# A change to a kernel

A Trainium2 kernel in Tile. Each change is traced through the code before it is run; then its result is given, and at the end why.

## The inputs

From the reference program:

~~~python
D_MODEL = 1024
BATCH = 1
SEQ = 256
DEPTH = 2
HGRN_HEADS = 8
HGRN_EXPAND = 128
HGRN_VDIM = 128
HGRN_KEY_WIDTH = HGRN_HEADS * HGRN_EXPAND
HGRN_VAL_WIDTH = HGRN_HEADS * HGRN_VDIM
HGRN_SCALE = HGRN_EXPAND ** -0.5
CHUNK = 64
F_MIN = 1e-6
CONV_CH = D_MODEL
CONV_K = 3
D_FF = 2816
N_EXPERTS = 8
TOP_K = 2
EPS = 1e-6
N_DENSE = (DEPTH + 1) // 2
N_MOE = DEPTH // 2
IN_SPLITS = (HGRN_KEY_WIDTH, HGRN_KEY_WIDTH, HGRN_VAL_WIDTH, HGRN_VAL_WIDTH,
             CONV_CH, CONV_CH, CONV_CH, D_MODEL, D_MODEL)
IN_WIDTH = sum(IN_SPLITS)
kernel_name = "hgrn2_shortconv_gated_merge_moe"
_drawn_inputs = setup_inputs
def setup_inputs(seed: int = 0) -> dict:
    key = jax.random.key(seed)
    ks = jax.random.split(key, 20)
    nrm = lambda k, shape, fan_in: jax.random.normal(k, shape, jnp.float32) * (fan_in ** -0.5)
    gain = lambda k, shape: 1.0 + 0.05 * jax.random.normal(k, shape, jnp.float32)
    return {
        "x": jax.random.normal(ks[0], (BATCH, SEQ, D_MODEL), jnp.float32),
        "w_in": nrm(ks[1], (DEPTH, D_MODEL, IN_WIDTH), D_MODEL),
        "lower_bounds": 0.1 * jax.random.normal(ks[2], (DEPTH, HGRN_KEY_WIDTH), jnp.float32),
        "hgrn_norm_w": gain(ks[3], (DEPTH, HGRN_VDIM)),
        "conv_w": nrm(ks[4], (DEPTH, CONV_K, CONV_CH), CONV_K),
        "w_proj_hgrn": nrm(ks[5], (DEPTH, HGRN_VAL_WIDTH, D_MODEL), HGRN_VAL_WIDTH),
        "w_proj_conv": nrm(ks[6], (DEPTH, CONV_CH, D_MODEL), CONV_CH),
        "w_out": nrm(ks[7], (DEPTH, D_MODEL, D_MODEL), D_MODEL),
        "norm_mix": gain(ks[8], (DEPTH, D_MODEL)),
        "norm_ffn": gain(ks[9], (DEPTH, D_MODEL)),
        "dense_w1": nrm(ks[10], (N_DENSE, D_MODEL, D_FF), D_MODEL),
        "dense_w3": nrm(ks[11], (N_DENSE, D_MODEL, D_FF), D_MODEL),
        "dense_w2": nrm(ks[12], (N_DENSE, D_FF, D_MODEL), D_FF),
        "router_w": nrm(ks[13], (N_MOE, D_MODEL, N_EXPERTS), D_MODEL),
        "expert_w1": nrm(ks[14], (N_MOE, N_EXPERTS, D_MODEL, D_FF), D_MODEL),
        "expert_w3": nrm(ks[15], (N_MOE, N_EXPERTS, D_MODEL, D_FF), D_MODEL),
        "expert_w2": nrm(ks[16], (N_MOE, N_EXPERTS, D_FF, D_MODEL), D_FF),
        "final_norm": gain(ks[17], (D_MODEL,)),
    }
def setup_inputs(seed=0):
    import zlib
    import numpy as np
    out = dict(_drawn_inputs(seed))
    spreads = {}
    factors = {'lower_bounds': 4.987}
    for name, (base, spread) in spreads.items():
        noise = np.random.default_rng([zlib.crc32(name.encode()), seed]).standard_normal(out[name].shape)
        drawn = base * np.exp(spread * noise) if base else spread * noise
        out[name] = __import__('jax').numpy.asarray(drawn.astype(out[name].dtype))
    for name, factor in factors.items():
        out[name] = (out[name] * factor).astype(out[name].dtype)
    return out
~~~

## The kernel

This version passes the check below. Parts that the changes do not touch are left out, as marked.

~~~python
from collections import deque
from contextlib import ExitStack, nullcontext
import concourse.bass as bass
import concourse.tile as tile
from concourse import mybir
from concourse._compat import with_exitstack
from concourse.masks import make_identity
F32 = mybir.dt.float32
F32R = mybir.dt.float32r
I32 = mybir.dt.int32
AF = mybir.ActivationFunctionType
ALU = mybir.AluOpType
AX = mybir.AxisListType
D = 1024
KT = D // 128
S = 256
TT = S // 128
H = 8
NL = 2
FF = 2816
NE = 8
EPS = 1e-6
# ... lines 23 to 28 stand in the diff
                 dense_w2, router_w, expert_w1, expert_w3, expert_w2, final_norm, out):
    nc = tc.nc
    PS = bass.MemoryType.PSUM
    consts = ctx.enter_context(tc.tile_pool(name="consts", bufs=1))
    raws = ctx.enter_context(tc.tile_pool(name="raws", bufs=4))
    his = ctx.enter_context(tc.tile_pool(name="his", bufs=3))
    los = ctx.enter_context(tc.tile_pool(name="los", bufs=2))
    big = ctx.enter_context(tc.tile_pool(name="big", bufs=1))
    small = ctx.enter_context(tc.tile_pool(name="small", bufs=2))
    psum = ctx.enter_context(tc.tile_pool(name="psum", bufs=2, space=PS))
    def bc_row(ap1d, n):
        return bass.AP(tensor=ap1d.tensor, offset=ap1d.offset, ap=[[0, 128], [1, n]])
    def split(src, hi, lo):
        nc.scalar.activation(hi, src, AF.Copy)
        nc.vector.tensor_tensor(lo, src, hi.bitcast(F32), op=ALU.subtract)
    ring = {"raw": deque([None] * 4), "lo": deque([None]), "fine": 0, "order": []}
    def more(*tags):
        ring["raw"].extend(tags)
    def less(*tags):
        for tag in tags:
            if tag in ring["raw"]:
                ring["raw"].remove(tag)
    def from_ring(kind, pool, shape, dt):
        tag = ring[kind][0]
        ring[kind].rotate(-1)
        if tag is None:
            return pool.tile(shape, dt, tag=kind, name="w" + kind)
        return big.tile(shape, dt, tag=tag, name="w" + kind)
    def wload(src2d, k0, nk, c0, ncol):
        ap = src2d[k0 * 128:(k0 + nk) * 128, c0:c0 + ncol].rearrange("(k p) c -> p k c", p=128)
        r = from_ring("raw", raws, [128, nk, ncol], F32)
        nc.sync.dma_start(r, ap)
        hi = his.tile([128, nk, ncol], F32R, tag="hi", name="whi")
        lo = from_ring("lo", los, [128, nk, ncol], F32R)
        order = ring["order"].pop(0) if ring["order"] else (None, None)
        step = 512 if ring["fine"] else nk * ncol
        ring["fine"] = max(ring["fine"] - 1, 0)
        rf, hf, lf = (a.rearrange("p k c -> p (k c)") for a in (r, hi, lo))
        for k in range(0, nk * ncol, step):
            ks = slice(k, k + step)
            with behind(order[0]):
                nc.scalar.activation(hf[:, ks], rf[:, ks], AF.Copy)
# ... lines 71 to 76 stand in the diff
        return [(None, None), (None, None), (None, d), (a, d)]
    beside = []
    def tick():
        while beside:
            try:
                next(beside[0])
                return
            except StopIteration:
                beside.pop(0)
    def flush(left=0):
        while len(beside) > left:
            tick()
    def mm_cols(src2d, c0, ncol, hh, hl, after={}):
        nct = ncol // 128
        ps = psum.tile([128, nct, S], F32, tag="mm", name="psb")
        nh = (KT * ncol + 2047) // 2048
        per = KT // nh
        for half in range(nh):
            wh, wl = wload(src2d, half * per, per, c0, ncol)
            for k in range(per):
                kt = half * per + k
                for ct in range(nct):
                    cs = slice(ct * 128, ct * 128 + 128)
                    first = kt == 0 and ct % 2 == 0
                    last = kt == KT - 1
                    o = ps[:, ct, :]
                    nc.tensor.matmul(o, wh[:, k, cs], hh[:, kt, :], start=first, stop=False,
                                     skip_group_check=True)
                    nc.tensor.matmul(o, wh[:, k, cs], hl[:, kt, :], start=False, stop=False,
                                     skip_group_check=True)
                    nc.tensor.matmul(o, wl[:, k, cs], hh[:, kt, :], start=False, stop=last,
                                     skip_group_check=True)
                for step in after.get(kt, ()):
                    step()
            tick()
        return ps
    def mm_toks(src2d, c0, hh, hl, after={}):
        ps = psum.tile([128, TT, 512], F32, tag="mm", name="psa")
        for half in range(2):
            wh, wl = wload(src2d, half * 4, 4, c0, 512)
            for k in range(4):
                kt = half * 4 + k
                for t in range(TT):
                    ts = slice(t * 128, t * 128 + 128)
                    o = ps[:, t, :]
                    nc.tensor.matmul(o, hh[:, kt, ts], wh[:, k, :], start=kt == 0, stop=False)
                    nc.tensor.matmul(o, hh[:, kt, ts], wl[:, k, :], start=False, stop=False)
                    nc.tensor.matmul(o, hl[:, kt, ts], wh[:, k, :], start=False, stop=kt == KT - 1)
                for step in after.get(kt, ()):
                    step()
            tick()
        return ps
    xt = consts.tile([128, TT, D], F32, name="xt")
    xsrc = x[0].rearrange("(t p) d -> p t d", p=128)
    prow = [consts.tile([n, 128], F32, name="prow") for n in (16, 80)]
    MIX, FFN_, CONV, LB, PEND = 0, 16, 32, 80, 96
    nc.scalar.dma_start(prow[0], norm_mix.rearrange("l (c p) -> (l c) p", p=128))
    nc.sync.dma_start(xt[:, 0, :], xsrc[:, 0, :])
    nc.sync.dma_start(xt[:, 1, :], xsrc[:, 1, :])
# ... lines 136 to 138 left out
    ident = consts.tile([128, 128], F32, name="ident")
    make_identity(nc, ident)
    mhalf = consts.tile([128, 2 * H], F32, name="mhalf")
    nc.vector.memset(mhalf, -0.5)
    msq = consts.tile([128, 2, TT], F32, name="msq")
    rstd = consts.tile([128, TT], F32, name="rstd")
    def square(t, dh, tag="st11"):
        cs = slice(dh * 512, dh * 512 + 512)
        nc.scalar.activation(big.tile([128, 512], F32, tag=tag, name="junk"), xt[:, t, cs], AF.Square, scale=1.0 / 32,
                             accum_out=msq[:, dh, t:t + 1])
    def make_rstd(ts=slice(0, TT)):
        r = rstd[:, ts]
        nc.vector.scalar_tensor_tensor(r, msq[:, 0, ts], EPS, msq[:, 1, ts], op0=ALU.add, op1=ALU.add)
        nc.gpsimd.tensor_tensor(r, r, mhalf[:, ts], op=ALU.pow)
    def big8(tag, shape, dt=F32):
        return big.tile(shape, dt, tag=tag, name=tag)
    pcol = consts.tile([128, PEND], F32, name="pcol")
    def params(i, c0, n):
        pcp = psum.tile([128, 512], F32, tag="mm", name="pcp")
        nc.tensor.transpose(pcp[:, 0:n], prow[i], ident[0:n, 0:n])
        nc.vector.tensor_copy(pcol[:, c0:c0 + n], pcp[:, 0:n])
    params(0, MIX, 16)
    def to_cols(src, tags):
        hh, hl = (big8(tag, [128, KT, S], F32R) for tag in tags)
        for j in range(KT // 2):
            ps = transposed(src, j)
            split(ps, hh[:, 2 * j:2 * j + 2, :], hl[:, 2 * j:2 * j + 2, :])
        return hh, hl
    def transposed(src, j):
        ps = psum.tile([128, 2, S], F32, tag="so"[j % 2], name="pst")
        for i in range(2):
            kt = 2 * j + i
            for t in range(TT):
                nc.tensor.transpose(ps[:, i, t * 128:t * 128 + 128], src[:, t, kt * 128:kt * 128 + 128], ident)
        return ps
    def scaled_split(src, wcol, hi, lo):
        nc.scalar.activation(hi, src, AF.Copy, scale=wcol)
        return nc.vector.scalar_tensor_tensor(lo, src, wcol, hi.bitcast(F32), op0=ALU.mult, op1=ALU.subtract)
    cur = {}
    def cols(w, half):
        if half == 0:
            cur["x"] = [big8(tag, [128, KT, S], F32R) for tag in ("hlA", "hlB")]
        hh, hl = cur["x"]
        for j in range(half * 2, half * 2 + 2):
            ps = transposed(xt, j)
            for i in range(2):
                kt = 2 * j + i
                scaled_split(ps[:, i, :], pcol[:, w + kt:w + kt + 1], hh[:, kt, :], hl[:, kt, :])
    rbc = consts.tile([128, S], F32, name="rbc")
    def make_rbc():
        make_rstd()
        dg = big.tile([128, S], F32, tag="st00", name="dg")
        for t in range(TT):
            nc.vector.tensor_scalar(dg[:, t * 128:t * 128 + 128], ident, rstd[:, t:t + 1], None, op0=ALU.mult)
        ps = psum.tile([128, S], F32, tag="o", name="prb")
        nc.tensor.matmul(ps, ones, dg, start=True, stop=True)
        nc.vector.tensor_copy(rbc, ps)
    def by_rbc(out, src):
        n = src.shape[1]
        return nc.vector.tensor_tensor(out, src, rbc[:, None, :].to_broadcast([128, n, S]), op=ALU.mult)
    ones = consts.tile([128, 128], F32, name="ones")
    nc.gpsimd.memset(ones, 1.0)
    cols(MIX, 0)
    cols(MIX, 1)
    lb = consts.tile([128, NL, H], F32, name="lb")
    om = consts.tile([128, NL, H], F32, name="om")
    def bounds():
        l0, l1 = pcol[:, LB:LB + 8], pcol[:, LB + 8:PEND]
        sm = consts.tile([128, 6, H], F32, name="sm")
        mx, e0, e1, sinv, s0, s1 = (sm[:, i, :] for i in range(6))
# ... lines 209 to 214 left out
        nc.vector.tensor_tensor(s0, e0, sinv, op=ALU.mult)
# ... lines 216 to 226 left out
    nc.gpsimd.affine_select(out=up, in_=up, pattern=[[1, 128]], compare_op=ALU.is_ge, fill=0.0,
                            base=-1, channel_multiplier=-1)
    iota = consts.tile([128, 128], F32, name="iota")
    nc.gpsimd.iota(iota, pattern=[[1, 128]], base=0, channel_multiplier=0,
                   allow_small_or_imprecise_dtypes=True)
# ... lines 232 to 249 left out
    def scores(fc, kk, qq, st):
        mul = lambda o, a, b: nc.vector.tensor_tensor(o, a, b, op=ALU.mult)
        rc = big8("bu", [128, 2, 1024])
        for g in range(2):
# ... lines 254 to 267 left out
            for t in range(TT):
                ts = slice(t * 128, t * 128 + 128)
                ps = psum.tile([128, 4, 128], F32, tag="s", name="psd")
                for i in range(4):
                    nc.tensor.matmul(ps[:, i, :], kk[g][:, i, ts], qq[g][:, i, ts], start=i == 0, stop=True,
                                     skip_group_check=True)
# ... lines 274 to 281 left out
            for m in levels:
                nb = 64 // m
                for t in range(TT):
# ... lines 285 to 287 left out
                    if m >= 32:
                        for b in range(nb):
                            rows = slice(2 * m * b, 2 * m * b + m)
                            for i in range(4):
                                nc.tensor.matmul(ps[rows, i, b, :], kk[g][:, i, t * 128 + 2 * m * b:t * 128 + 2 * m * b + m],
                                                 qv[:, i, b, m:2 * m], start=i == 0, stop=True,
                                                 skip_group_check=True)
                            nc.scalar.activation(sv[rows, :, b, m:2 * m], ps[rows, :, b, :], AF.Copy)
                        continue
                    for i in range(4):
                        nc.tensor.matmul(ps[:, i], kk[g][:, i, t * 128:t * 128 + 128],
                                         qv[:, i, :, m:2 * m], start=i == 0, stop=True,
                                         skip_group_check=True)
# ... lines 301 to 345 left out
    moe_ps, last = {}, {}
# ... lines 347 to 361 left out
        hc = big.tile([128, 4, 128], F32, tag=("st02", "st12")[t], name="hc")
        moe_ps["hc", t, half] = hc
        ps = psum.tile([128, 4, 128], F32, tag="s", name="pst")
# ... lines 365 to 369 left out
        for kt in range(half * 4, half * 4 + 4):
# ... lines 371 to 373 left out
        xw, hh, hl = (moe_ps[n] for n in ("xw", "hh", "hl"))
        cs = slice(half * 512, half * 512 + 512)
# ... lines 376 to 378 left out
        xw, hh, hl = (moe_ps[n] for n in ("xw", "hh", "hl"))
        cs = slice(half * 512, half * 512 + 512)
# ... lines 381 to 394 left out
        sel, posm, pp = (moe_ps[n][:, t] for n in ("sel", "posm", "pp"))
# ... lines 396 to 398 left out
        nc.vector.scalar_tensor_tensor(posm, pp, 1.0, sel, op0=ALU.add, op1=ALU.mult)
    def mixer(l):
        wi = w_in[l]
        hh, hl = cur["x"]
        ring["fine"] = 4
        def first():
# ... lines 405 to 414 left out
        fc, kk, qq = ([a[:, g] for g in range(2)] for a in (fall, kall, qall))
# ... lines 416 to 432 left out
        st = [[big.tile([128, 4, 128], F32, tag=f"st{g}{p}", name="st") for p in range(3)]
# ... lines 434 to 462 left out
        bu = big8("bu", [128, KT, S])
# ... lines 464 to 491 left out
        for g in range(2):
            ps = mm_cols(w_proj_conv[l], g * 512, 512, ych, ycl)
            gs = slice(g * 4, g * 4 + 4)
            nc.vector.tensor_tensor(sg[8][:, gs, :], sg[8][:, gs, :], ps, op=ALU.mult)
            if g == 0:
                flush()
                oh, ol = to_cols(on, ("hlA", "hlB"))
                if l % 2 == 1:
                    more("v", "tokA")
                    ring["lo"] = deque([None, None, "tokB"])
        mh, ml = (big8(tag, [128, KT, S], F32R) for tag in ("hlC", "hlD"))
        for g in range(2):
            ps = mm_cols(w_proj_hgrn[l], g * 512, 512, oh, ol)
            for i in range(2):
                gs = slice(g * 4 + i * 2, g * 4 + i * 2 + 2)
                nc.vector.tensor_tensor(sg[7][:, gs, :], sg[7][:, gs, :], ps[:, i * 2:i * 2 + 2, :], op=ALU.mult)
                nc.vector.tensor_tensor(sg[7][:, gs, :], sg[7][:, gs, :], sg[8][:, gs, :], op=ALU.add)
                split(sg[7][:, gs, :], mh[:, gs, :], ml[:, gs, :])
        if l % 2 == 1:
            more("sg8")
            route_start(l)
        for g in range(2):
            def done(t, src):
                cs = slice(g * 512, g * 512 + 512)
                nc.vector.tensor_tensor(xt[:, t, cs], xt[:, t, cs], src, op=ALU.add)
                if l % 2 == 1 and t == g == 1:
                    last["cols"] = route_cols(1, 1)
                    with behind(last["cols"]):
                        route_rows(1, 1)
                with behind(last.get("cols")):
                    square(t, g)
# ... lines 523 to 527 left out
            if l % 2 == 0:
                ps = mm_toks(w_out[l], 512, mh, ml, {3: [lambda: cols(FFN_ + 8 * l, 0)]})
# ... lines 530 to 532 left out
            psg = [psum.tile([128, 512], F32, tag="mm", name="psa") for _ in range(TT)]
            parts = [wload(w_out[l], 0, 4, 512, 512)]
            parts.append(wload(w_out[l], 4, 4, 512, 512))
            for t in range(TT):
                for kt in range(KT):
                    wh, wl = (a[:, kt % 4, :] for a in parts[kt // 4])
                    ts = slice(t * 128, t * 128 + 128)
                    o = psg[t]
                    nc.tensor.matmul(o, mh[:, kt, ts], wh, start=kt == 0, stop=False)
                    nc.tensor.matmul(o, mh[:, kt, ts], wl, start=False, stop=False)
                    nc.tensor.matmul(o, ml[:, kt, ts], wh, start=False, stop=kt == KT - 1)
                    for step, *args in PLAN.get(t * KT + kt, ()):
# ... lines 545 to 555 left out
    def dense(l):
        hh, hl = cur["x"]
        ring["fine"] = 4
        enter = {1: [lambda: cols(FFN_ + 8 * l, 1)], 5: [make_rbc]}
        j = l // 2
        pend = None
        ys = []
        def load(c0, n, d0, dn):
            return wload(dense_w2[j], c0 // 128, n // 128, d0, dn)
        def down(c0, n, ah, al, w, dh, cs):
            nt = n // 128
            for k in range(nt):
                for t in range(TT):
                    ts = slice(t * 128, t * 128 + 128)
                    o, wh, wl = ys[t * 2 + dh], w[0][:, k, cs], w[1][:, k, cs]
                    last = c0 + n == FF and k == nt - 1
                    nc.tensor.matmul(o, ah[:, k, ts], wh, start=c0 == 0 and k == 0, stop=False)
                    nc.tensor.matmul(o, ah[:, k, ts], wl, start=False, stop=False)
                    nc.tensor.matmul(o, al[:, k, ts], wh, start=False, stop=last)
        lo_, hi_ = slice(0, 512), slice(512, 1024)
        for ci, (c0, n) in enumerate(FCH):
            nt = n // 128
            pa = mm_cols(dense_w1[j], c0, n, hh, hl, enter if ci == 0 else {})
            sa = big8(("fc", "kk")[ci % 2], [128, nt, S])
            by_rbc(sa, pa)
            nc.scalar.activation(sa, sa, AF.Silu)
            pb = mm_cols(dense_w3[j], c0, n, hh, hl)
            nc.vector.tensor_tensor(sa, sa, pb, op=ALU.mult)
            ah = big8(("qq", "v")[ci % 2], [128, nt, S], F32R)
            al = big8(("bu", "sg7")[ci % 2], [128, nt, S], F32R)
            split(sa, ah, al)
            if ci == 0:
                ys = [psum.tile([128, 512], F32, tag="o" if i < 2 else "s", name="y") for i in range(4)]
            elif c0 + n < FF:
                for dh in range(2):
                    down(*pend, load(*pend[:2], dh * 512, 512), dh, lo_)
            else:
                def add(dh):
                    cs = (lo_, hi_)[dh]
                    for t in range(TT):
                        nc.vector.scalar_tensor_tensor(xt[:, t, cs], ys[t * 2 + dh], rstd[:, t:t + 1], xt[:, t, cs],
                                                       op0=ALU.mult, op1=ALU.add)
                    for t in range(TT):
                        square(t, dh)
                w0 = load(*pend[:2], 0, 512)
                w = load(c0, n, 0, 1024)
                down(*pend, w0, 0, lo_)
                down(c0, n, ah, al, w, 0, lo_)
                add(0)
                ring["lo"] = deque(["tokB"])
                w1 = load(*pend[:2], 512, 512)
                ring["lo"] = deque([None])
                down(*pend, w1, 1, lo_)
                cols(MIX + 8 * (l + 1), 0)
                down(c0, n, ah, al, w, 1, hi_)
                add(1)
            pend = (c0, n, ah, al)
    def finish():
        fin = big8("bu", [128, TT, D])
        osrc = out[0].rearrange("(t p) d -> p t d", p=128)
        for t in range(TT):
            make_rstd(slice(t, t + 1))
        for t in range(TT):
            for dh in range(2):
                cs = slice(dh * 512, dh * 512 + 512)
                nc.vector.scalar_tensor_tensor(fin[:, t, cs], xt[:, t, cs], rstd[:, t:t + 1], wbf[:, cs],
                                               op0=ALU.mult, op1=ALU.mult)
# ... lines 623 to 644 stand in the diff
                nc.vector.tensor_tensor(tmp, lg, s, op=ALU.mult)
                nc.vector.tensor_reduce(top[:, i, :], tmp, axis=AX.X, op=ALU.add)
            nc.vector.tensor_tensor(mx2, top[:, 0, :], top[:, 1, :], op=ALU.max)
            for i in range(2):
                nc.vector.tensor_tensor(top[:, i, :], top[:, i, :], mx2, op=ALU.subtract)
            nc.scalar.activation(top, top, AF.Exp)
            nc.vector.tensor_tensor(mx2, top[:, 0, :], top[:, 1, :], op=ALU.add)
            nc.vector.reciprocal(mx2, mx2)
            for i in range(2):
                nc.vector.tensor_tensor(top[:, i, :], top[:, i, :], mx2, op=ALU.mult)
            for t in range(TT):
                nc.vector.tensor_scalar(gates[:, t, :], s1[:, t, :], top[:, 0, t:t + 1], None, op0=ALU.mult)
                nc.vector.scalar_tensor_tensor(gates[:, t, :], s2[:, t, :], top[:, 1, t:t + 1], gates[:, t, :],
                                               op0=ALU.mult, op1=ALU.add)
        def late():
            nc.vector.tensor_scalar(s1, rank, 0.0, None, op0=ALU.is_equal)
            nc.vector.tensor_scalar(s2, rank, 1.0, None, op0=ALU.is_equal)
            make_gates()
            for t in range(TT):
# ... lines 664 to 857 stand in the diff
            dense(l)
        else:
            moe(l)
_INS = ['x', 'w_in', 'lower_bounds', 'hgrn_norm_w', 'conv_w', 'w_proj_hgrn', 'w_proj_conv', 'w_out',
        'norm_mix', 'norm_ffn', 'dense_w1', 'dense_w3', 'dense_w2', 'router_w', 'expert_w1',
        'expert_w3', 'expert_w2', 'final_norm']
_OUTS = [((1, 256, 1024), 'float32')]
def kernel(**inputs):
    import numpy as _np
    import concourse.bacc as _bacc
    import concourse.tile as _tile
    from concourse import mybir as _mybir
    from concourse.bass_utils import run_bass_kernel_spmd as _run
    nc = _bacc.Bacc("TRN2", target_bir_lowering=False, num_devices=1)
    arrays, args = {}, []
    for name in _INS:
        a = _np.ascontiguousarray(inputs[name])
        arrays[f"in_{name}_dram"] = a
        args.append(nc.dram_tensor(f"in_{name}_dram", a.shape, _mybir.dt.from_np(a.dtype), kind="ExternalInput").ap())
    for i, (shape, dtype) in enumerate(_OUTS):
        dt = _mybir.dt.from_np(_np.dtype(dtype))
        args.append(nc.dram_tensor(f"out_{i}_dram", shape, dt, kind="ExternalOutput").ap())
    with _tile.TileContext(nc) as tc:
        trunk_kernel(tc, *args)
    r = _run(nc, [arrays], core_ids=[0])
    got = tuple(r.results[0][f"out_{i}_dram"] for i in range(len(_OUTS)))
    return got[0]
~~~

## The check

Each version is built for the chip and then run in the instruction-level simulator with its race detector on. The run must end, and the outputs must be finite and agree with the reference within bounds. A version can fail by a data race, a semaphore race, a deadlock, NaN or inf, wrong values, a read of memory that it has not written, or a refusal by the build. The simulator fills memory that was never written with NaN and refuses most reads of bytes that still belong to an earlier tile. Tile gives a tile its slot at its first write; tiles of one tag take their slots in the order in which the code first writes them, while other ready work may be reordered; a deadlock over slots is found when the kernel is built.

## Change 1, to the kernel above

~~~diff
--- before.py
+++ after.py
@@ -23,6 +23,8 @@
 F_MIN = 1e-6
 QSCALE = 128 ** -0.5
 FCH = [(c, min(512, FF - c)) for c in range(0, FF, 512)]
+ECH = [(0, 1024), (1024, 1024), (2048, 768)]
+CAP = 96
 @with_exitstack
 def trunk_kernel(ctx: ExitStack, tc: tile.TileContext, x, w_in, lower_bounds, hgrn_norm_w, conv_w,
                  w_proj_hgrn, w_proj_conv, w_out, norm_mix, norm_ffn, dense_w1, dense_w3,
@@ -71,6 +73,10 @@
             with behind(order[1]):
                 nc.vector.tensor_tensor(lf[:, ks], rf[:, ks], hf[:, ks].bitcast(F32), op=ALU.subtract)
         return hi, lo
+    def wraw(src2d, k0, nk, c0, ncol):
+        r = from_ring("raw", raws, [128, nk, ncol], F32)
+        nc.sync.dma_start(r, src2d[k0 * 128:(k0 + nk) * 128, c0:c0 + ncol].rearrange("(k p) c -> p k c", p=128))
+        return r
     def behind(ins):
         return nullcontext() if ins is None else tc.issue_after(ins.ins)
     def ORDER(a, d):
@@ -623,22 +629,21 @@
                 nc.sync.dma_start(osrc[:, t, cs], fin[:, t, cs])
     def moe(l):
         j = l // 2
-        ring["fine"] = 4
         make_rstd()
-        less("bu", "kk")
-        more("hlC", "hlD")
+        rstdb = big.tile([128, TT, 128], F32, tag="st10", name="rstdb")
+        for t in range(TT):
+            nc.scalar.activation(rstdb[:, t, :], ones, AF.Copy, scale=rstd[:, t:t + 1])
+        less("kk")
+        more("kk", "tokB")
         hh, hl, lg, rank, sel, posm, pp = (moe_ps[n] for n in ("hh", "hl", "lg", "rank", "sel", "posm", "pp"))
         s1 = consts.tile([128, TT, NE], F32, name="sel1")
         s2 = consts.tile([128, TT, NE], F32, name="sel2")
-        rg = consts.tile([128, TT, NE, 2], F32, name="rg")
-        sc = consts.tile([128, NE, 2], F32, name="sc")
-        nc.vector.tensor_copy(rg[:, :, :, 0], rstd[:, :, None].to_broadcast([128, TT, NE]))
+        gates = consts.tile([128, TT, NE], F32, name="gates")
         cnt = consts.tile([128, 1], F32, name="cnt")
         cnti = consts.tile([128, 1], I32, name="cnti")
         tmp = consts.tile([128, TT, NE], F32, name="rtmp")
         top = consts.tile([128, 2, TT], F32, name="top")
         mx2 = consts.tile([128, TT], F32, name="mx2")
-        gates = rg[:, :, :, 1]
         def make_gates():
             nc.vector.tensor_tensor(lg, lg, rstd[:, :, None].to_broadcast([128, TT, NE]), op=ALU.mult)
             for i, s in enumerate((s1, s2)):
@@ -664,194 +669,194 @@
                 nc.tensor.matmul(pp[:, 2, :], ones, sel[:, t, :], start=False, stop=t == 1, skip_group_check=True)
             nc.vector.tensor_reduce(cnt, pp[:, 2, :], axis=AX.X, op=ALU.max)
             nc.vector.tensor_copy(cnti, cnt)
+        PW = CAP + NE * CAP + 64
+        P2 = big8("sg7", [128, TT, PW], F32R)
+        P = [P2[:, t] for t in range(TT)]
+        nc.gpsimd.memset(P2[:, :, 0:CAP].bitcast(F32), 0.0)
+        nc.gpsimd.memset(P2[:, :, 3 * CAP:3 * CAP + 64].bitcast(F32), 0.0)
+        nc.gpsimd.memset(P2[:, :, CAP + NE * CAP:PW].bitcast(F32), 0.0)
+        PT2 = big8("hlC", [128, 2, 4, S], F32R)
+        nc.gpsimd.memset(PT2.bitcast(F32), 0.0)
         def slots(base):
-            P2 = big8("sg7", [128, TT, NE, 128], F32R)
-            P = [P2[:, t] for t in range(TT)]
             def hot(e2, ts=range(TT)):
                 for t in ts:
                     for e in (2 * e2, 2 * e2 + 1):
-                        d = nc.vector.tensor_scalar(P[t][:, e, :], iota, float(base + 1), posm[:, t, e:e + 1],
-                                                    op0=ALU.add, op1=ALU.is_equal)
+                        d = nc.vector.tensor_scalar(P[t][:, CAP + CAP * e:2 * CAP + CAP * e], iota[:, 0:CAP], float(base + 1),
+                                                    posm[:, t, e:e + 1], op0=ALU.add, op1=ALU.is_equal)
                 return d
-            def hot_t():
-                PT = big8("v", [128, NE, S], F32R)
-                for e2 in range(NE // 2):
-                    ps = psum.tile([128, 2, S], F32, tag="s", name="ppt")
-                    for i in range(2):
-                        for t in range(TT):
-                            nc.tensor.transpose(ps[:, i, t * 128:t * 128 + 128],
-                                                P[t][:, 2 * e2 + i, :].bitcast(F32), ident)
-                    nc.scalar.activation(PT[:, 2 * e2:2 * e2 + 2, :], ps, AF.Copy)
-                if base == 0:
-                    by_slot(0, slice(1, 2))
-                return PT
+            def turn_hot(e):
+                PT = PT2[:, e % 2]
+                for t in range(TT):
+                    ps = psum.tile([128, 4, 128], F32, tag="s", name="ppt")
+                    for w, c0 in enumerate([CAP + CAP * e] + [CAP * e + 32 * g for g in range(3)]):
+                        nc.tensor.transpose(ps[:, w, :], P[t][:, c0:c0 + 128].bitcast(F32), ident)
+                    ts = slice(t * 128, t * 128 + 128)
+                    nc.scalar.activation(PT[0:CAP, 0, ts], ps[0:CAP, 0, :], AF.Copy)
+                    nc.vector.tensor_copy(PT[CAP:128, 1:4, ts], ps[CAP:128, 1:4, :])
             def gather(e2, first=False):
-                xh = big8(("bu", "fc")[e2 % 2], [128, KT, 256], F32R)
-                xl = big8(("kk", "qq")[e2 % 2], [128, KT, 256], F32R)
-                def prod(pg, jj, part, t):
+                xf = big8(("bu", "hlD")[e2 % 2], [128, KT, 2 * CAP])
+                pc = slice(CAP + 2 * CAP * e2, CAP + 2 * CAP * e2 + 256)
+                def prod(pg, jj, t):
                     for i in range(2):
                         dsl = slice((2 * jj + i) * 128, (2 * jj + i) * 128 + 128)
-                        last["prod"] = nc.tensor.matmul(pg[:, i, :], part[:, t, dsl], P[t][:, 2 * e2:2 * e2 + 2, :],
-                                                        start=t == 0 and i == 0, stop=t == 1,
-                                                        skip_group_check=True)
-                def take(pg, jj, part):
-                    js = slice(2 * jj, 2 * jj + 2)
-                    if part is hh:
-                        nc.scalar.activation(xh[:, js, :], pg, AF.Copy)
-                    elif jj == 1:
-                        nc.scalar.activation(xl[:, js, :], pg, AF.Copy)
-                    else:
-                        last["gather"] = nc.vector.tensor_copy(xl[:, js, :], pg)
+                        for part in (hh, hl):
+                            last["prod"] = nc.tensor.matmul(pg[:, i, :], part[:, t, dsl], P[t][:, pc],
+                                                            start=t == 0 and i == 0 and part is hh,
+                                                            stop=t == 1 and part is hl, skip_group_check=True)
+                def factors():
+                    pr = psum.tile([128, 2 * CAP], F32, tag="s", name="pr")
+                    rb = big.tile([128, 2 * CAP], F32, tag="st00", name="rb")
+                    for t in range(TT):
+                        nc.tensor.matmul(pr, rstdb[:, t, :], P[t][:, pc.start:pc.start + 2 * CAP].bitcast(F32),
+                                         start=t == 0, stop=t == 1)
+                    nc.scalar.activation(rb, pr, AF.Copy)
+                    return rb
+                def take(pg, jj, rb):
+                    last["gather"] = nc.vector.tensor_tensor(xf[:, 2 * jj:2 * jj + 2, :], pg[:, :, 0:2 * CAP],
+                                                             rb[:, None, :].to_broadcast([128, 2, 2 * CAP]), op=ALU.mult)
                 if first:
                     hot(e2, [0])
-                    pgs = {}
+                    pgs = []
                     for jj in range(KT // 2):
-                        if jj < 2:
+                        if jj % 2 == 0:
                             both = psum.tile([128, 2, 2, 256], F32, tag="mm", name="pg")
-                        for pi, part in enumerate((hh, hl)):
-                            if jj < 2:
-                                pgs[jj, pi] = both[:, pi]
-                            elif jj == 2:
-                                pgs[jj, pi] = psum.tile([128, 2, 256], F32, tag="s", name="pg")
-                            if jj < 3:
-                                prod(pgs[jj, pi], jj, part, 0)
+                        pgs.append(both[:, jj % 2])
+                        prod(pgs[jj], jj, 0)
                     route_slots(1)
                     last["hot"] = hot(e2, [1])
+                    rb = factors()
                     for jj in range(KT // 2):
-                        for pi, part in enumerate((hh, hl)):
-                            if jj == 3:
-                                pgs[jj, pi] = psum.tile([128, 2, 256], F32, tag="os"[pi], name="pg")
-                                prod(pgs[jj, pi], jj, part, 0)
-                            prod(pgs[jj, pi], jj, part, 1)
-                            take(pgs[jj, pi], jj, part)
+                        prod(pgs[jj], jj, 1)
+                        take(pgs[jj], jj, rb)
                 else:
+                    rb = factors()
                     for jj in range(KT // 2):
-                        for part in (hh, hl):
-                            pg = psum.tile([128, 2, 256], F32, tag="s", name="pg")
-                            for t in range(TT):
-                                prod(pg, jj, part, t)
-                            take(pg, jj, part)
-                by_slot(e2, slice(0, 1 if first else 2))
-                return xh, xl
-            def by_slot(e2, which):
-                pr = psum.tile([128, 2, 2], F32, tag="s", name="pr")
-                for i in range(2):
+                        pg = psum.tile([128, 2, 256], F32, tag="s", name="pg")
+                        for t in range(TT):
+                            prod(pg, jj, t)
+                        take(pg, jj, rb)
+                return xf
+            def lanes(out, by_lane, w, n, start, stop, rounds=range(3)):
+                for g in rounds:
+                    for lane in range(4):
+                        c0 = n * (g if lane < 3 else 3)
+                        nc.tensor.matmul(out(g)[32 * lane:32 * lane + 32, 0:n], by_lane(g if lane == 3 else lane, lane),
+                                         w[:, c0:c0 + n], start=start and g != 1, stop=stop, skip_group_check=True)
+            def up_proj(src, c0, n, ps, xf, e):
+                for part in range(KT // 2):
+                    w = wraw(src, part * 2, 2, c0, n)
+                    for k in range(2):
+                        kt = part * 2 + k
+                        s0 = (e % 2) * CAP
+                        lanes(lambda g: ps[:, g, :], lambda g, lane: xf[:, kt, s0 + 32 * g:s0 + 32 * g + 32], w[:, k], n // 4,
+                              kt == 0, kt == KT - 1)
+                    tick()
+            def turn(e, c0, n, sa, ys):
+                th = his.tile([128, 6, 128], F32, tag="hi", name="the")
+                sf = sa.rearrange("p g c -> p (g c)")
+                pa = psum.tile([128, 4, 128], F32, tag="s", name="pta")
+                for k in range(4):
+                    nc.tensor.transpose(pa[:, k, :], sf[:, k * 128:k * 128 + 128], ident)
+                nc.scalar.activation(th[:, 0:4, :], pa, AF.Copy)
+                pb = psum.tile([128, 2, 128], F32, tag="s", name="ptb")
+                if n == 1024:
+                    for k in range(2):
+                        nc.tensor.transpose(pb[:, k, :], sf[:, (4 + k) * 128:(4 + k) * 128 + 128], ident)
+                    nc.vector.tensor_copy(th[:, 4:6, :], pb)
+                else:
+                    one = lambda o, a, b, first: nc.tensor.matmul(o, a, b, start=first, stop=True, skip_group_check=True)
+                    for g in range(3):
+                        one(pb[:, 1, 32 * g:32 * g + 32], sa[:, g, 64:192], ident[:, CAP:128], g == 0)
+                    one(pb[0:64, 0, 0:CAP], sf[:, 512:576], ident[:, 0:CAP], False)
+                    for g in range(3):
+                        one(pb[64:128, 0, 32 * g:32 * g + 32], sa[:, g, 0:64], ident[:, CAP:128], False)
+                    nc.vector.tensor_copy(th[:, 4:6, 0:CAP], pb[:, :, 0:CAP])
+                return e, c0, n, th, ys
+            def down(e, c0, n, th, ys, final=False):
+                out = lambda g: ys[g // 2][:, 256 * (g % 2):256 * (g % 2) + 256]
+                def stat(k):
+                    if k < 6:
+                        return lambda g, lane: th[:, k, 32 * g:32 * g + 32]
+                    return lambda g, lane: th[:, 2 * g + k - 6, CAP:128]
+                ws = []
+                for k in range(n // 128):
+                    if k % 2 == 0:
+                        w = wraw(expert_w2[j, e], c0 // 128 + k, 2, 0, D)
+                        ws += [w[:, 0], w[:, 1]]
+                    if not final:
+                        lanes(out, stat(k), ws[k], 256, c0 == k == 0, c0 + 128 * k + 128 == FF)
+                if final:
+                    for rounds in (range(2), range(2, 3)):
+                        for k in range(n // 128):
+                            lanes(out, stat(k), ws[k], 256, False, c0 + 128 * k + 128 == FF, rounds)
+                if c0 + n == FF:
+                    y = los.tile([128, 2, 3 * 256], F32R, tag="lo", name="y")
+                    for cs, src in ((slice(0, 512), ys[0]), (slice(512, 768), ys[1][:, 0:256])):
+                        split(src, y[:, 0, cs], y[:, 1, cs])
+                    beside.append(scatter(e, y))
+            def scatter(e, y):
+                PT = PT2[:, e % 2]
+                for dh in range(2):
+                    cs = slice(dh * 512, dh * 512 + 512)
                     for t in range(TT):
-                        nc.tensor.matmul(pr[:, i, which], P[t][:, 2 * e2 + i, :].bitcast(F32),
-                                         rg[:, t, 2 * e2 + i, which], start=t == 0 and i == 0, stop=t == 1,
-                                         skip_group_check=True)
-                nc.vector.tensor_copy(sc[:, 2 * e2:2 * e2 + 2, which], pr[:, :, which])
-            def up_proj(src, c0, n, o, xh, xl, es):
-                nh = (KT * n + 2047) // 2048
-                per = KT // nh
-                for half in range(nh):
-                    wh, wl = wload(src, half * per, per, c0, n)
-                    for k in range(per):
-                        kt = half * per + k
-                        nc.tensor.matmul(o, xh[:, kt, es], wh[:, k, :], start=kt == 0, stop=False)
-                        nc.tensor.matmul(o, xh[:, kt, es], wl[:, k, :], start=False, stop=False)
-                        nc.tensor.matmul(o, xl[:, kt, es], wh[:, k, :], start=False, stop=kt == KT - 1)
-            def turn(e, c0, n, ci, sa, ys):
-                nt = n // 128
-                ps = psum.tile([128, nt, 128], F32, tag="s", name="pta")
-                for k in range(nt):
-                    nc.tensor.transpose(ps[:, k, :], sa[:, k * 128:k * 128 + 128], ident)
-                ah = big.tile([128, nt, 128], F32R, tag=f"st{ci % 2}1", name="ahe")
-                al = big.tile([128, nt, 128], F32R, tag=f"st{ci % 2}2", name="ale")
-                split(ps, ah, al)
-                return e, c0, n, ah, al, ys
-            def down(e, c0, n, ah, al, ys, PT, halves=(0, 1)):
-                nt = n // 128
-                for d0, dn in ([(h * 512, 512) for h in halves] if n == 512 else [(0, 1024)]):
-                    wh, wl = wload(expert_w2[j, e], c0 // 128, nt, d0, dn)
-                    for dh in range(dn // 512):
-                        for k in range(nt):
-                            o = ys[d0 // 512 + dh]
-                            ds_ = slice(dh * 512, dh * 512 + 512)
-                            first = c0 == 0 and k == 0
-                            end = c0 + n == FF and k == nt - 1
-                            nc.tensor.matmul(o, ah[:, k, :], wh[:, k, ds_], start=first, stop=False)
-                            nc.tensor.matmul(o, ah[:, k, :], wl[:, k, ds_], start=False, stop=False)
-                            nc.tensor.matmul(o, al[:, k, :], wh[:, k, ds_], start=False, stop=end)
-                if c0 + n == FF:
-                    if e % 2 == 0:
-                        last["y"] = big8("tokA", [128, 2, D], F32R)
-                        for dh in range(2):
-                            cs = slice(dh * 512, dh * 512 + 512)
-                            gated(ys[dh], e, [last["y"][:, q, cs] for q in range(2)])
-                        return
-                    for dh in range(2):
-                        cs = slice(dh * 512, dh * 512 + 512)
-                        odd = [big.tile([128, 512], F32R, tag=tag, name="y")
-                               for tag in (("st01", "st02"), ("st00", "st10"))[dh]]
-                        gated(ys[dh], e, odd)
-                        for t in range(TT):
-                            ps = psum.tile([128, 512], F32, tag="mm" if e == NE - 1 and dh == 1 else "s", name="psc")
-                            for i, y in enumerate(([last["y"][:, q, cs] for q in range(2)], odd)):
-                                for q in range(2):
-                                    nc.tensor.matmul(ps, PT[:, e - 1 + i, t * 128:t * 128 + 128], y[q],
-                                                     start=i == q == 0, stop=i == q == 1)
-                            nc.vector.tensor_tensor(xt[:, t, cs], xt[:, t, cs], ps, op=ALU.add)
-                            if e == NE - 1:
-                                square(t, dh, "kk")
-            def gated(src, e, y):
-                g = sc[:, e, 1:2]
-                nc.scalar.activation(y[0], src, AF.Copy, scale=g)
-                nc.vector.scalar_tensor_tensor(y[1], src, g, y[0].bitcast(F32), op0=ALU.mult, op1=ALU.subtract)
+                        ts = slice(t * 128, t * 128 + 128)
+                        ps = psum.tile([128, 512], F32, tag="mm" if e == NE - 1 and dh == 1 else "s", name="psc")
+                        work = [(slice(0, 512), 0, slice(0, 512))]
+                        if dh == 1:
+                            work = [(slice(0, 256), 0, slice(512, 768))]
+                            work += [(slice(256, 512), 1 + g, slice(g * 256, g * 256 + 256)) for g in range(3)]
+                        for i, (o, w, c) in enumerate(work):
+                            for q in range(2):
+                                nc.tensor.matmul(ps[:, o], PT[:, w, ts], y[:, q, c], start=i == q == 0,
+                                                 stop=q == 1 and i in (0, 3), skip_group_check=True)
+                        nc.vector.scalar_tensor_tensor(xt[:, t, cs], ps, gates[:, t, e:e + 1], xt[:, t, cs],
+                                                       op0=ALU.mult, op1=ALU.add)
+                        if e == NE - 1:
+                            square(t, dh, "kk")
+                        yield
             pend = None
-            PT = None
             if base > 0:
                 hot(0)
             nxt = gather(0, base == 0)
-            if base == 0:
-                c, d = last["cols"], last["hot"]
-                ring["order"] = [(None, None), (None, d), (c, d), (c, d)]
             d_gather, p_gather = last["gather"], last["prod"]
             for e in range(NE):
                 if e % 2 == 0:
-                    xh, xl = nxt
-                es = slice((e % 2) * 128, (e % 2) * 128 + 128)
+                    xf = nxt
                 ys = [psum.tile([128, 512], F32, tag="o", name="ye") for _ in range(2)]
-                for ci, (c0, n) in enumerate(FCH):
+                for ci, (c0, n) in enumerate(ECH):
                     final = e == NE - 1 and c0 + n == FF
-                    if final:
-                        ring["fine"] = 5
-                    ab = psum.tile([128, 2, 512], F32, tag="mm", name="ab")
-                    up_proj(expert_w1[j, e], c0, n, ab[:, 0, 0:n], xh, xl, es)
+                    pa = psum.tile([128, 4, 256], F32, tag="mm", name="pa")
+                    up_proj(expert_w1[j, e], c0, n, pa, xf, e)
                     if e == 0 and ci == 0:
                         with behind(d_gather), behind(p_gather):
                             for e2 in range(1, NE // 2):
                                 hot(e2)
                             if base == 0:
                                 late()
-                    if base == 0 and e == 0 and ci == 4:
-                        less("tokA")
-                    if e == 0 and ci == 3:
-                        less("v")
-                        PT = hot_t()
                     if pend is not None:
                         pend = turn(*pend)
-                    up_proj(expert_w3[j, e], c0, n, ab[:, 1, 0:n], xh, xl, es)
-                    if e % 2 == 1 and e + 1 < NE and ci == 2:
-                        less("fc", "qq")
-                        nxt = gather(e // 2 + 1)
-                    if pend is not None and not final:
-                        down(*pend, PT)
-                    sa = big.tile([128, n], F32, tag=f"st{ci % 2}0", name="sae")
-                    nc.scalar.activation(sa, ab[:, 0, 0:n], AF.Silu, scale=sc[:, e, 0:1])
-                    nc.vector.scalar_tensor_tensor(sa, ab[:, 1, 0:n], sc[:, e, 0:1], sa, op0=ALU.mult, op1=ALU.mult)
-                    if final:
-                        down(*pend, PT, [0])
-                        end = turn(e, c0, n, ci, sa, ys)
-                        down(*pend, PT, [1])
-                        down(*end, PT)
-                    pend = (e, c0, n, ci, sa, ys)
+                    pb = psum.tile([128, 4, 256], F32, tag="mm", name="pb")
+                    up_proj(expert_w3[j, e], c0, n, pb, xf, e)
+                    if ci == 1:
+                        turn_hot(e)
+                        if e % 2 == 1 and e + 1 < NE:
+                            nxt = gather(e // 2 + 1)
+                    q = n // 4
+                    sa = his.tile([128, 3, q], F32, tag="hi", name="sae")
+                    nc.scalar.activation(sa, pa[:, 0:3, 0:q], AF.Silu)
+                    nc.vector.tensor_tensor(sa, sa, pb[:, 0:3, 0:q], op=ALU.mult)
+                    if pend is not None:
+                        down(*pend)
+                    pend = (e, c0, n, sa, ys)
+            down(*turn(*pend), final=True)
+            flush()
         slots(0)
         finish()
         n_max = nc.values_load(cnti[0:1, 0:1], min_val=0, max_val=S)
-        with tc.If(n_max > 128):
-            slots(128)
-            finish()
+        for base in (CAP, 2 * CAP):
+            with tc.If(n_max > base):
+                slots(base)
+                finish()
     for l in range(NL):
         mixer(l)
         if l % 2 == 0:
~~~

### Trace

1. Hunks.
- Adds `ECH` (1024, 1024, 768) and `CAP = 96`.
- Adds `wraw`: an fp32 weight DMA into the raw ring, without a hi/lo split.
- Head of `moe`: new `rstdb` (tag st10) and `gates`; the ring drops "kk" and appends "kk", "tokB"; `less("bu")` and `more("hlC","hlD")` go.
- Body: `P2` (sg7) and `PT2` (hlC), both F32R, with memsets; new `hot`, `turn_hot`, `gather` (tags bu/hlD), `lanes`, `up_proj`, `turn`, `down`, `scatter`; `sa` and `th` on tag "hi", `y` on tag "lo"; two `tc.If` blocks.

2. Raw ring. The mixer prints `more("v", "tokA")` and `more("sg8")`. The old `moe` removed "bu", "kk", "fc" and "qq", so left-out lines add them. Does "bu" stay in the ring while `xf` uses it? The diff replaces `less("bu", "kk")` by `less("kk")`, and no other `less` remains in `moe`.
- `gather(0)` allocates `xf = big8("bu", ...)`, in a pool with `bufs=1`.
- This `xf` is read in `up_proj` for e=0 and e=1, over 24 `wraw` calls per expert.
- A ring of four `None` entries plus about eight tags turns completely within that span.
- If "bu" is in the ring, one weight tile takes tag "bu". Its DMA needs the release of `xf`, and later matmuls that read `xf` accumulate into `pa` after matmuls that read this weight tile. That is a slot cycle.
- `less` tests `if tag in ring["raw"]`, so it tolerates an absent tag, and the `more` call that would add "bu" is in left-out lines. The cycle is possible but not shown.

3. "tokB" in the raw ring. `hh`, `hl` of `moe_ps` are read by gathers up to e=5. Their tags are left out. The passing code puts "tokB" into the lo ring during the mixer and "tokA" into raw, so neither tag held `hh`/`hl` there. `wload` is no longer called in `moe`, so the lo ring does not rotate. `hlD` was lent to the ring before, so it is free for `xf`.

4. `hot` and the layout of `P`. PW = 96+768+64 = 928. Expert e owns columns 96+96e to 192+96e.
- The memsets cover 0:96, 288:352 and 864:928.
- The first gather reads `pc` = 96:352. `hot(0)` writes 96:288 and the memset covers 288:352.
- e2=3 reads 672:928, which ends at PW.
- `turn_hot(7)` reads 768:896, then 672, 704 and 736 plus 128, all written.
- Transposed row 96+r for c0 = 96e+32g is column 96(e+1)+32g+r, which is slot 32g+r of expert e. That matches lane 3.

5. PSUM flags in `lanes`. `pa` is [128,4,256]: g=0,1 sit in bank A and g=2 in bank B. Each lane writes one quadrant. The Trainium skill, "PSUM — Partial Sum Buffer", states that a start clears the bits of its bank on the quadrants written only.
- At kt=0, g=0 starts, g=1 finds clear bits and overwrites, and g=2 starts bank B.
- For `ys`, g=0,1 are in `ys[0]` and g=2 in `ys[1]`, the same pattern.
- The final `down` has c0=2048 and rightly accumulates.
- Lane 3 writes at partition 96. The Trainium skill, "TensorE: Matmul & The Clock Gate", lists 96 as a legal column position. All four lanes contract over partitions 0 to 127, so they are one row tile.

6. Layout for n=1024. Lane l<3, round g holds slots 32l.. and column quarter g. Lane 3, round g holds slots 32g.. and quarter 3.
- `sf` block k is quarter k//2, half k%2. `th[:,k,32g..]` for k<6 gives ff rows 128k.. for slot group g.
- k=6,7 take `th[:, 2g+k-6, 96:128]`, which is quarter 3 for group g. The indices agree with `ws[k]`.

7. Layout for n=768, q=192. Lanes 0–2 hold ff columns 0:576, and lane 3 holds 576:768.
- Blocks 0–3 are plain transposes of 0:512.
- Block 4: rows 0:64 come from `sf[:,512:576]`, rows 64:128 from lane 3 `sa[:,g,0:64]`, which is ff 576:640.
- Block 5 is `sa[:,g,64:192]`, ff 640:768.
- The first matmul has M=128 and clears all four quadrants of the bank; the later ones write disjoint columns or quadrants.
- `stat(k<6)` reads only columns 0:96 of `th`, so the unwritten `th[:,4:6,96:128]` is never read.

8. `scatter`. For dh=1, columns 256:512 sum three products of `PT[:,1+g]` with `y` quarter g.
- Rows 0:96 of `PT[:,1:4]` and rows 96:128 of `PT[:,0]` keep the memset zeros.
- `scatter(e)` is queued at e+1, ci=0 and drained by four `tick()` calls in the w1 `up_proj` of ci=1. The first three finish in three ticks and the fourth yield in the fourth.
- `turn_hot(e+2)` rewrites that half much later. `y` has two slots.
- The gate is applied per token with `gates`, written in `late()` at e=0.

9. Slots. Tag "mm" has two slots, and `pa`, `pb` are released by the Silu and the multiply before the next chunk. In the first gather, `pp` may hold an "mm", "s" or "o" slot; its tag is left out. `route_slots(1)` needs `pp` while both `both` tiles are live, as with the old two `both` tiles. `ys` needs both "o" slots at the first `down`, after `late()` has finished with `pp`. On "hi" (3 slots) at most `sa` pending, `th` and the new `sa` are live.

10. F32R producers. In the printed passing code every F32R matmul operand is written through an F32R-typed output, as in `split` and the old `hot`. The change adds `nc.gpsimd.memset(PT2.bitcast(F32), 0.0)` and the `P2` memsets, which write through an fp32 view. `prod` reads 288:352 of `P` as F32R, and `scatter` reads the zero rows of `PT` as F32R. The Trainium skill does not say whether the build checks this. It is a new kind of producer, and the point stays open. The mixing rule holds elsewhere: `factors`, `lanes` and `one` are fp32 on both sides.

11. Space. `P2` is 2·928·4 = 7424 B, `PT2` 8192 B, `xf` 6144 B, `wraw` tiles 8192 B at most; all fit the 8 KiB tags. "tokB" held 8 KiB lo tiles already.

12. The `If` blocks. The mean count per expert is 64, so counts above 96 can occur. `P2` and `PT2` are allocated outside and stay live through both blocks. `finish()` takes "bu" after `xf` is dead. `rstdb` is a copy made before `finish` rewrites `rstd`. `late()` also scales `lg` only for base 0. Raw-ring tiles inside the blocks are allocated there.

13. Weighing. The index arithmetic, PSUM flags and first reads close on printed lines. Two points remain open: the "bu" slot cycle of step 2, which depends on a left-out `more`, and the fp32-view memsets of step 10. The removed `less("fc", "qq")` suggests the left-out lines lend several mixer tags, and the old `less("bu", "kk")` stood exactly where `xh`, `xl` took those two tags, which makes it likely that "bu" is in the ring. With it there, the cycle is certain on every schedule and is found at build. A deadlock over the "bu" slot is the forecast.

Verdict before the run: it deadlocks (chance of passing: 30 in 100).

### Result

The version passed the check. It also gave the right result on a Trainium2 chip.

## Why change 1 passed

A near version read memory that it had not written, or went out of bounds:

~~~text
RuntimeError: Attempt to read data for sbuf tensor sg7_7748 (id: 535) accessed memory that's potentially conflicting with
  - sg7_5630 (line 160, id: 396)
~~~

From that version to this one:

~~~diff
--- before.py
+++ after.py
@@ -674,4 +674,5 @@
         P = [P2[:, t] for t in range(TT)]
         nc.gpsimd.memset(P2[:, :, 0:CAP].bitcast(F32), 0.0)
+        nc.gpsimd.memset(P2[:, :, 3 * CAP:3 * CAP + 64].bitcast(F32), 0.0)
         nc.gpsimd.memset(P2[:, :, CAP + NE * CAP:PW].bitcast(F32), 0.0)
         PT2 = big8("hlC", [128, 2, 4, S], F32R)
~~~

The tightest access is the first gather. `pc = slice(CAP + 2 * CAP * e2, CAP + 2 * CAP * e2 + 256)` is 96:352 for e2=0, but `hot(0)` writes only 96:288. Columns 288:480 come from `hot(1)`, which is issued later under `behind(d_gather), behind(p_gather)`. So `prod` reads 64 columns that no `hot` has written yet. The line `nc.gpsimd.memset(P2[:, :, 3 * CAP:3 * CAP + 64].bitcast(F32), 0.0)` writes exactly 288:352.

The near version lacks that line. The deciding rule comes from the check and the message: the simulator refuses a read of bytes that still belong to an earlier tile. `P2` is `big8("sg7", ...)`. The message names `sg7_7748` reading bytes of `sg7_5630`, likely `P2` and the mixer's `sg[7]`. It names no instruction; the reader is likely the first `prod` matmul.

The kernel before the change had no overhang: `prod` read `P[t][:, 2 * e2:2 * e2 + 2, :]`, all of it written by `hot`. Here `take` keeps only `pg[:, :, 0:192]`, so the stale columns would likely reach only discarded output on a chip (not run).

The other margins close the same way: 864:928 for e2=3, and 0:96 for `turn_hot(0)`.

The trace in hindsight. Steps 2 and 13 went wrong. Step 2 said the old `moe` removed "bu", "kk", "fc" and "qq", "so left-out lines add them". Step 13 then called it "likely that "bu" is in the ring". Both took a `less` call as evidence of membership, though step 2 still ended, rightly, at "possible but not shown". The printed guard `if tag in ring["raw"]`, which step 2 itself quoted, makes `less` harmless on an absent tag. The printed `more` calls in the mixer name only "v", "tokA" and "sg8". No printed line puts "bu" in the ring, so step 13 should have left the cycle as unshown instead of forecasting it. The ring size of "about eight tags" was also a guess. The build found no slot deadlock, so "bu" is likely absent from the ring.

Step 10's open point was no fault: the build accepted the memsets through an fp32 view, and the chip result was right. Step 4 checked the real risk correctly. The counts of steps 4 to 8, 11 and 12 hold on recount.

To carry over. When a matmul operand slice is wider than what its producer has written so far, on a tile that reuses a tag, list the columns written under the new tile before the first read. A guarded removal of a tag does not show that the tag was in the ring; look for the line that adds it.
